# A change to a kernel

A Trainium2 kernel in Tile. Each change is traced through the code before it is run; then its result is given, and at the end why.

## The inputs

From the reference program:

~~~python
D_MODEL = 2048
BATCH = 1
SEQ = 512
DEPTH = 2
N_MIXERS = 2
NORM_EPS = 1e-6
ATT_HEADS = 16
ATT_HEAD_DIM = 128
ATT_WIDTH = ATT_HEADS * ATT_HEAD_DIM
IDX_HEADS = 16
IDX_HEAD_DIM = 64
TOPK_MAX = 256
Q_BLOCK = 128
A_IN = 4 * ATT_WIDTH + IDX_HEADS * IDX_HEAD_DIM + IDX_HEAD_DIM + IDX_HEADS
REL_BUCKETS = 32
REL_MAX_DIST = 128
SSM_EXPAND = 2
SSM_INNER = SSM_EXPAND * D_MODEL
SSM_HEAD_DIM = 64
SSM_HEADS = SSM_INNER // SSM_HEAD_DIM
SSM_GROUPS = 8
SSM_STATE = 128
SSM_CONV = 4
SSM_CHUNK = 128
SSM_CONV_CH = SSM_INNER + 2 * SSM_GROUPS * SSM_STATE
B_IN = SSM_INNER + SSM_CONV_CH + SSM_HEADS
N_A_LAYERS = (DEPTH + N_MIXERS - 1) // N_MIXERS
N_B_LAYERS = DEPTH // N_MIXERS
kernel_name = "hybrid_dsa_ssd_interleaved"
_drawn_inputs = setup_inputs
def setup_inputs(seed: int = 0) -> dict:
    key = jax.random.key(seed)
    ks = jax.random.split(key, 16)
    f32 = jnp.float32
    x = jax.random.normal(ks[0], (BATCH, SEQ, D_MODEL), f32)
    norm_w = 1.0 + 0.02 * jax.random.normal(ks[1], (DEPTH, D_MODEL), f32)
    a_w_in = jax.random.normal(ks[2], (N_A_LAYERS, D_MODEL, A_IN), f32) * D_MODEL ** -0.5
    a_w_out = jax.random.normal(ks[3], (N_A_LAYERS, ATT_WIDTH, D_MODEL), f32) * ATT_WIDTH ** -0.5
    rel_bias = 0.5 * jax.random.normal(ks[4], (REL_BUCKETS, ATT_HEADS), f32)
    b_w_in = jax.random.normal(ks[5], (N_B_LAYERS, D_MODEL, B_IN), f32) * D_MODEL ** -0.5
    b_conv_w = jax.random.normal(ks[6], (N_B_LAYERS, SSM_CONV, SSM_CONV_CH), f32) * SSM_CONV ** -0.5
    b_conv_b = 0.01 * jax.random.normal(ks[7], (N_B_LAYERS, SSM_CONV_CH), f32)
    dt0 = jnp.exp(jax.random.uniform(ks[8], (N_B_LAYERS, SSM_HEADS), f32,
                                     math.log(1e-3), math.log(1e-1)))
    b_dt_bias = dt0 + jnp.log(-jnp.expm1(-dt0))
    b_a_log = jnp.log(jax.random.uniform(ks[9], (N_B_LAYERS, SSM_HEADS), f32, 1.0, 16.0))
    b_d = 1.0 + 0.1 * jax.random.normal(ks[10], (N_B_LAYERS, SSM_HEADS), f32)
    b_norm_w = 1.0 + 0.02 * jax.random.normal(ks[11], (N_B_LAYERS, SSM_INNER), f32)
    b_w_out = jax.random.normal(ks[12], (N_B_LAYERS, SSM_INNER, D_MODEL), f32) * SSM_INNER ** -0.5
    final_norm_w = 1.0 + 0.02 * jax.random.normal(ks[13], (D_MODEL,), f32)
    return {"x": x, "norm_w": norm_w, "a_w_in": a_w_in, "a_w_out": a_w_out, "rel_bias": rel_bias,
            "b_w_in": b_w_in, "b_conv_w": b_conv_w, "b_conv_b": b_conv_b, "b_dt_bias": b_dt_bias,
            "b_a_log": b_a_log, "b_d": b_d, "b_norm_w": b_norm_w, "b_w_out": b_w_out,
            "final_norm_w": final_norm_w}
def setup_inputs(seed=0):
    import zlib
    import numpy as np
    out = dict(_drawn_inputs(seed))
    spreads = {}
    factors = {'b_conv_b': 5.589, 'b_norm_w': 4.043, 'final_norm_w': 2.774}
    for name, (base, spread) in spreads.items():
        noise = np.random.default_rng([zlib.crc32(name.encode()), seed]).standard_normal(out[name].shape)
        drawn = base * np.exp(spread * noise) if base else spread * noise
        out[name] = __import__('jax').numpy.asarray(drawn.astype(out[name].dtype))
    for name, factor in factors.items():
        out[name] = (out[name] * factor).astype(out[name].dtype)
    return out
~~~

## The kernel

This version passes the check below. Parts that the changes do not touch are left out, as marked.

~~~python
import math
from contextlib import ExitStack
import numpy as np
import concourse.bass as bass
import concourse.tile as tile
from concourse import mybir
from concourse._compat import with_exitstack
F32 = mybir.dt.float32
F32R = mybir.dt.float32r
AF = mybir.ActivationFunctionType
ALU = mybir.AluOpType
AX = mybir.AxisListType.X
P = 128
S = 512
D = 2048
KD = D // P
NB = S // P
HA = 16
HI = 64
TOPK = 128
EPS = 1e-6
INNER = 4096
KI = INNER // P
HB = 64
G = 8
STATE = 128
LEAD = 3
HOP = 2
WARM = 10
NEG = -1e30
FILL = -1e37
GONE = -3e38
C_NW0, C_NW1, C_FW, C_BNW, C_CW, C_CB, C_D = 0, 16, 32, 48, 80, 272, 320
NCOLS = 352
@with_exitstack
def kernel_body(
# ... lines 37 to 45 left out
    wbo: bass.AP,
    cols_in: bass.AP,
    heads_in: bass.AP,
    rel_in: bass.AP,
    onehot_in: bass.AP,
    outT: bass.AP,
):
    nc = tc.nc
    ve, sc, te, gp, sy = nc.vector, nc.scalar, nc.tensor, nc.gpsimd, nc.sync
    const = ctx.enter_context(tc.tile_pool(name="const", bufs=1))
    raw_pool = ctx.enter_context(tc.tile_pool(name="raw", bufs=3))
    slots = ctx.enter_context(tc.tile_pool(name="slots", bufs=86))
    small = ctx.enter_context(tc.tile_pool(name="small", bufs=24))
    banks = ctx.enter_context(tc.tile_pool(name="banks", bufs=4, space=bass.MemoryType.PSUM))
    dram = ctx.enter_context(tc.tile_pool(name="dram", bufs=1, space=bass.MemoryType.DRAM))
    ctx.enter_context(tc.manual_schedule())
    def T(name, dt=F32):
        return slots.tile([P, S], dt, tag="u", name=name)
    def SM(name, n=4):
        return small.tile([P, 4], F32, tag="sm", name=name)[:, :n]
    def PS(name):
        return banks.tile([P, S], F32, tag="s", name=name)
    def PS2(name):
        return late_banks[0].tile([P, 2, S], F32, tag="y", name=name)
    early_banks = [ExitStack()]
    early_banks.append(early_banks[0].enter_context(
        tc.tile_pool(name="banks_a", bufs=4, space=bass.MemoryType.PSUM)))
    late_banks = []
    def PSA(name):
        return early_banks[1].tile([P, S], F32, tag="a", name=name)
    def change_banks():
        early_banks[0].close()
        late_banks.append(ctx.enter_context(tc.tile_pool(name="banks_b", bufs=2, space=bass.MemoryType.PSUM)))
    def f(ap):
        return ap.bitcast(F32)
    def mul(out, a, b):
        ve.tensor_tensor(out=out, in0=a, in1=b, op=ALU.mult)
    def add(out, a, b):
        ve.tensor_tensor(out=out, in0=a, in1=b, op=ALU.add)
    def sub(out, a, b):
        ve.tensor_tensor(out=out, in0=a, in1=b, op=ALU.subtract)
    def split(hi, lo, src):
        sc.copy(out=hi, in_=src)
        yield HOP
        sub(lo, src, f(hi))
    def split_scaled(name, src, col):
        hi, lo = T(name + "h", F32R), T(name + "l", F32R)
        sc.activation(out=hi, in_=src, func=AF.Copy, scale=col)
        yield HOP
        ve.scalar_tensor_tensor(out=lo, in0=src, scalar=col, in1=f(hi), op0=ALU.mult, op1=ALU.subtract)
        return hi, lo
    ones = const.tile([P, P], F32, name="ones")
    ve.memset(ones, 1.0)
    warm = PS("warm")
    for _ in range(WARM):
        te.matmul(warm[:, :P], ones, ones, start=True, stop=True)
    def keep_warm(n):
        w = PS("warm")
        for _ in range(n):
            te.matmul(w[:, :P], ones, ones, start=True, stop=True)
    cols = const.tile([P, NCOLS], F32, name="cols")
    heads = const.tile([HB, 2], F32, name="heads")
    nw0 = const.tile([P, KD], F32, name="nw0")
    sy.dma_start(out=nw0, in_=cols_in[:, C_NW0:C_NW1])
    def cols_load():
        sy.dma_start(out=cols, in_=cols_in)
    def scale_cols():
        ve.tensor_scalar(out=cols[:, C_CW:C_D], in0=cols[:, C_CW:C_D], scalar1=0.5, scalar2=None, op0=ALU.mult)
    def col(base, k):
        if base == C_NW0:
            return nw0[:, k : k + 1]
        return cols[:, base + k : base + k + 1]
    ident = const.tile([P, P], F32, name="ident")
    tri = const.tile([P, P], F32, name="tri")
    cmax = const.tile([P, P], F32, name="cmax")
    m0 = const.tile([P, P], F32, name="m0")
    ve.memset(cmax, 3e38)
    ve.memset(m0, 0.0)
    gp.affine_select(out=ident, in_=ones, pattern=[[1, P]], compare_op=ALU.is_equal, fill=0.0,
                     base=0, channel_multiplier=-1)
    gp.affine_select(out=tri, in_=ones, pattern=[[1, P]], compare_op=ALU.is_ge, fill=0.0,
                     base=0, channel_multiplier=-1)
    gp.affine_select(out=cmax, in_=cmax, pattern=[[-1, P]], compare_op=ALU.is_ge, fill=FILL,
                     base=0, channel_multiplier=1)
    gp.affine_select(out=m0, in_=m0, pattern=[[-1, P]], compare_op=ALU.is_ge, fill=NEG,
                     base=0, channel_multiplier=1)
    rbc = const.tile([P, S], F32, name="rbc")
    rcol = const.tile([P, 4], F32, name="rcol")
    sc.copy(out=rcol, in_=ones[:, :4])
    qscale = const.tile([P, 4], F32, name="qscale")
    iwc = const.tile([P, NB, HA], F32, name="iwc")
    dt_tok = const.tile([P, NB, HB], F32, name="dt_tok")
    aloc = const.tile([P, NB, HB], F32, name="aloc")
    dtd = const.tile([P, 2, HB], F32, name="dtd")
    negA = const.tile([HB, 1], F32, name="negA")
    threads = []
    now = [0]
    def spawn(gen, delay=1):
        threads.append([now[0] + delay, gen])
    def run(gen):
        if gen is not None:
            spawn(gen, 0)
            step_threads()
    def step_threads():
        for th in list(threads):
            while th[0] <= now[0]:
                try:
                    th[0] = now[0] + max(next(th[1]) or 1, 1)
                except StopIteration:
                    threads.remove(th)
                    break
    class Dense:
        def __init__(self, src, ncol, nk, operand, evac, t0=0, t1=S, packed=False, early=None,
                     order=None, keep=(), given=None, bank=None):
            self.bank = bank
            self.order = list(order or range(nk // 4))
            self.keep, self.given = keep, given
            self.src, self.ncol, self.nk, self.operand, self.evac = src, ncol, nk, operand, evac
            self.t0, self.t1, self.packed, self.early = t0, t1, packed, early
            self.raw = {}
            self.w = {}
        def load(self, c, eng=sy):
            r = raw_pool.tile([P, 16 * P], F32, tag="raw", name="raw")
            src = self.src if self.nk == 16 else self.src[c]
            eng.dma_start(out=r[:, : 16 * self.ncol], in_=src.rearrange("p k j -> p (k j)"))
            n = 4 * self.ncol
            for u in range(4):
                self.raw[4 * c + u] = r[:, u * n : (u + 1) * n]
        def split_hi(self, u):
            n = 4 * self.ncol
            if self.given and u in self.given.keep:
                return
            if self.packed:
                w = T("wp", F32R).rearrange("p (k j) -> p k j", k=4)
                self.w[u] = [w[:, :, : self.ncol], w[:, :, self.ncol : 2 * self.ncol], w[:, :, : 2 * self.ncol]]
            else:
                self.w[u] = [T(nm, F32R)[:, :n].rearrange("p (k j) -> p k j", k=4) for nm in ("wh", "wl")]
            sc.copy(out=self.w[u][0], in_=self.raw[u].rearrange("p (k j) -> p k j", k=4))
        def split_lo(self, u):
            if self.given and u in self.given.keep:
                return
            hi, lo = self.w[u][:2]
            sub(lo, self.raw.pop(u).rearrange("p (k j) -> p k j", k=4), f(hi))
        def mm(self, u, kk):
            first = u == self.order[0] and kk == 0
            if first:
                self.acc = self.bank() if self.bank else PS("acc")
            ts, m = slice(self.t0, self.t1), self.ncol
            out = self.acc[:, : self.t1 - self.t0]
            held = self.given.w if self.given and u in self.given.keep else self.w
            w = [a[:, kk] for a in held[u]]
            k = 4 * u + kk
            xh, xl = self.operand(k)
            last = u == self.order[-1] and kk == 3
            if self.packed:
                te.matmul(out[: 2 * m], w[2], xh[:, ts], start=first, stop=last, skip_group_check=True)
                te.matmul(out[:m], w[0], xl[:, ts], start=False, stop=last, skip_group_check=True)
            else:
                te.matmul(out[:m], w[0], xh[:, ts], start=first, stop=False)
                te.matmul(out[:m], w[0], xl[:, ts], start=False, stop=False)
                te.matmul(out[:m], w[1], xh[:, ts], start=False, stop=last)
            if kk == 3 and u not in self.keep:
                del held[u]
            if last:
                run(self.evac(out if self.packed else out[:m]))
    class TokenMajor:
        given, early = None, None
        def __init__(self, src, operand, evac):
            self.src, self.operand, self.evac, self.nk = src, operand, evac, 64
            self.raw, self.w = {}, {}
        def load(self, c, eng=sy):
            r = raw_pool.tile([P, 16 * P], F32, tag="raw", name="raw")
            eng.dma_start(out=r, in_=self.src[c].rearrange("p k j -> p (k j)"))
            for u in range(4):
                self.raw[4 * c + u] = r[:, u * S : (u + 1) * S]
        def split_hi(self, u):
            self.w[u] = [T("wh", F32R), T("wl", F32R)]
            sc.copy(out=self.w[u][0], in_=self.raw[u])
        def split_lo(self, u):
            sub(self.w[u][1], self.raw.pop(u), f(self.w[u][0]))
        def mm(self, u, b):
            if u == 0 and b == 0:
                self.acc = [PSA("vacc") for _ in range(NB)]
            wh, wl = self.w[u]
            xh, xl = self.operand(u)
            bs, out = slice(b * P, (b + 1) * P), self.acc[b]
            te.matmul(out, xh[:, bs], wh, start=u == 0, stop=False)
            te.matmul(out, xh[:, bs], wl, start=False, stop=False)
            te.matmul(out, xl[:, bs], wh, start=False, stop=u == 15)
            if b == NB - 1:
                del self.w[u]
            if u == 15:
                run(self.evac(out, b))
    class FourTiles:
        given, early, nk = None, True, 64
        def __init__(self, src, evacs, t0):
            self.src, self.evacs, self.t0 = src, evacs, t0
            self.raw, self.w = {}, {}
        def load(self, k):
            load_x(k)
            if k < 4:
                self.raw[k] = T("rawu").rearrange("p (t j) -> p t j", t=4)
                sy.dma_start(out=self.raw[k], in_=self.src[:4, :, k].rearrange("t p j -> p t j"))
            elif k % 4 == 0:
                r = raw_pool.tile([P, 16 * P], F32, tag="raw", name="raw").rearrange("p (t k j) -> p t k j", t=4, k=4)
                sy.dma_start(out=r, in_=self.src[:4, :, k : k + 4].rearrange("t p k j -> p t k j"))
                for i in range(4):
                    self.raw[k + i] = r[:, :, i]
        def split_hi(self, k):
            self.x = prep_x(k)
            next(self.x)
            self.w[k] = [T("wh", F32R), T("wl", F32R)]
            sc.copy(out=self.cut(self.w[k][0]), in_=self.raw[k])
        def split_lo(self, k):
            for _ in self.x:
                pass
            hi, lo = self.w[k]
            sub(self.cut(lo), self.raw.pop(k), f(self.cut(hi)))
        def cut(self, w):
            return w.rearrange("p (t j) -> p t j", t=4)
        def mm(self, k, t):
            if k == 0 and t == 0:
                self.acc = [PSA("acc4")[:, : S - self.t0] for _ in range(4)]
            wh, wl = [a[:, t * P : (t + 1) * P] for a in self.w[k]]
            xh, xl = [a[:, self.t0 :] for a in xhl[k]]
            te.matmul(self.acc[t], wh, xh, start=k == 0, stop=False)
            te.matmul(self.acc[t], wh, xl, start=False, stop=False)
            te.matmul(self.acc[t], wl, xh, start=False, stop=k == KD - 1)
            if t == 3:
                del self.w[k]
            if k == KD - 1:
                run(self.evacs[t](self.acc[t]))
    tiles = []
    units = []
    hooks = {}
    def dense(src, ncol, nk, operand, evac, **kw):
        d = Dense(src, ncol, nk, operand, evac, **kw)
        tiles.append(d)
        if d.early is None:
            for u in d.order:
                units.append((d, u))
        return d
    def at_unit(idx, fn):
        hooks.setdefault(idx, []).append(fn)
    def rms_chain(acc, count, want_cols, done):
        ss = PS("ss")
        for b in range(NB):
            te.matmul(ss[:, b : b + 1], acc[:, b * P : (b + 1) * P], ones[:, 0:1], start=True, stop=True)
        r = yield from rsqrt_cols(ss[:, :4], count)
        yield 4
        bc = PS("bc")
        for b in range(NB):
            te.matmul(bc[:, b * P : (b + 1) * P], r[:, b : b + 1].to_broadcast([P, P]), ident,
                      start=True, stop=True)
        ve.tensor_copy(out=rbc, in_=bc)
        if want_cols:
            ve.tensor_copy(out=rcol, in_=r)
        if done:
            done()
    def rsqrt_cols(ss, count):
        n = ss.shape[1]
        v, r, t = SM("v", n), SM("r", n), SM("t", n)
        ve.tensor_scalar(out=v, in0=ss, scalar1=1.0 / count, scalar2=EPS, op0=ALU.mult, op1=ALU.add)
        sc.activation(out=t, in_=v, func=AF.Sqrt)
        yield HOP
        ve.reciprocal(out=r, in_=t)
        mul(t, r, r)
        ve.scalar_tensor_tensor(out=t, in0=t, scalar=-0.5, in1=v, op0=ALU.mult, op1=ALU.mult)
        ve.scalar_tensor_tensor(out=r, in0=t, scalar=1.5, in1=r, op0=ALU.add, op1=ALU.mult)
        return r
    class SquareSum:
        def __init__(self):
            self.acc = None
        def push(self, x):
            q = T("sq")
            sc.activation(out=q, in_=x, func=AF.Square)
            yield HOP
            if self.acc is None:
                self.acc = q
            else:
                add(self.acc, self.acc, q)
    xf, xhl = {}, {}
    def load_x(k):
        xf[k] = T("x")
        sy.dma_start(out=xf[k], in_=xT[k])
    def prep_x(k):
        xhl[k] = yield from split_scaled("x", xf[k], col(C_NW0, k))
    opA = lambda k: xhl[k]
    sum0 = SquareSum()
    def square_x():
        for k in range(KD):
            yield from sum0.push(xf.pop(k))
            yield 1
        yield 4
        yield from rms_chain(sum0.acc, D, True, after_rms0)
    def after_rms0():
        ve.tensor_scalar(out=qscale, in0=rcol, scalar1=P ** -0.5, scalar2=None, op0=ALU.mult)
    bias_scr = dram.tile([HA, P * 385], F32, name="bias_scr")
    def bias_setup():
        rel, oh = T("rel"), T("oh")
        sy.dma_start(out=rel[:32, :HA], in_=rel_in)
        sy.dma_start(out=oh[:32, :384], in_=onehot_in)
        yield 16
        r = PS("r")
        te.matmul(r[:HA, :384], rel[:32, :HA], oh[:32, :384], start=True, stop=True)
        rs, c0 = T("rs"), SM("c0", 1)
        ve.tensor_copy(out=c0[:HA], in_=r[:HA, 0:1])
        ve.tensor_scalar(out=rs[:HA, :384], in0=r[:HA, :384], scalar1=c0[:HA], scalar2=None, op0=ALU.subtract)
        dst = bias_scr.rearrange("h (p m) -> h p m", m=385)[:, :, 0:384]
        for g in range(4):
            sy.dma_start(out=dst[:, 32 * g : 32 * g + 32], in_=rs[:HA, None, :384].to_broadcast([HA, 32, 384]))
            yield 24
    def bias_load(h):
        b = T("bias")
        src = bias_scr[h : h + 1, 127 : 127 + P * 384]
        src = src.rearrange("o (p m) -> (o p) m", m=384)[:, 0:256]
        sy.dma_start(out=b[:, :256], in_=src)
        return b[:, :256]
    iqhl = {}
    ikhl = []
    score = {}
    sel = {}
    def evac_iq(t):
        def go(ps):
            a, b = T("iqa", F32R), T("iqb", F32R)
            for q, h, l in ((a, slice(0, HI), slice(HI, P)), (b, slice(HI, P), slice(0, HI))):
                sc.copy(out=q[h, :384], in_=ps[h])
                yield HOP
                sub(q[l, :384], ps[h], f(q[h, :384]))
            iqhl[t] = (a, b)
        return go
    def evac_idx(ps):
        ik, iw = T("ik"), T("iw")
        mul(ik[:HI], ps[:HI], rbc[:HI])
        mul(iw[HI : HI + HA], ps[HI : HI + HA], rbc[HI : HI + HA])
        hi, la, lb = T("ikh", F32R), T("ikla", F32R), T("iklb", F32R)
        ve.memset(f(la[HI:]), 0.0)
        ve.memset(f(lb[:HI]), 0.0)
        yield 1
        yield from split(hi[:HI], la[:HI], ik[:HI])
        sy.dma_start(out=f(hi[HI:]), in_=f(hi[:HI]))
        sy.dma_start(out=f(lb[HI:]), in_=f(la[:HI]))
        ikhl.extend([hi, la, lb])
        spawn(index_thread(iw), 14)
    def index_thread(iw):
        pt = PS("iwt")
        for b in range(NB):
            te.transpose(pt[:, b * HA : (b + 1) * HA], iw[HI : HI + HA, b * P : (b + 1) * P],
                         ident[HI : HI + HA, HI : HI + HA])
        ve.tensor_tensor(out=iwc, in0=pt[:, : NB * HA].rearrange("p (b h) -> p b h", h=HA),
                         in1=rcol[:, :, None].to_broadcast([P, NB, HA]), op=ALU.mult)
        ve.tensor_scalar(out=iwc, in0=iwc, scalar1=(HA * HI) ** -0.5, scalar2=None, op0=ALU.mult)
        yield 1
        hi, *los = ikhl
        for i in range(1, NB):
            w = (i + 1) * P
            s = T("score")
            score[i] = s
            for h in range(HA):
                q = iqhl[h // 2][h % 2]
                qs = slice((i - 1) * P, i * P)
                ps = PS("dots") if h % 3 == 2 else PSA("dots")
                te.matmul(ps[:, :w], q[:, qs], hi[:, :w], start=True, stop=False)
                te.matmul(ps[:, :w], q[:, qs], los[h % 2][:, :w], start=False, stop=True)
                rl = T("relu")
                yield 1
                sc.activation(out=rl[:, :w], in_=ps[:, :w], func=AF.Relu)
                yield HOP
                if h == 0:
                    ve.tensor_scalar(out=s[:, :w], in0=rl[:, :w], scalar1=iwc[:, i, h : h + 1], scalar2=None,
                                     op0=ALU.mult)
                else:
                    ve.scalar_tensor_tensor(out=s[:, :w], in0=rl[:, :w], scalar=iwc[:, i, h : h + 1],
                                            in1=s[:, :w], op0=ALU.mult, op1=ALU.add)
            dg = s[:, i * P : w]
            ve.tensor_tensor(out=dg, in0=dg, in1=cmax, op=ALU.min)
            spawn(topk_thread(i, w))
        iqhl.clear()
        ikhl.clear()
    def topk_thread(i, w):
        s = score.pop(i)
        for r in range(TOPK // 8):
            m8 = small.tile([P, 8], F32, tag="m8", name="m8")
            ve.max(out=m8, in_=s[:, :w])
            ve.match_replace(out=s[:, :w], in_to_replace=m8, in_values=s[:, :w], imm_value=GONE)
            yield i + 1
        ve.tensor_scalar(out=s[:, :w], in0=s[:, :w], scalar1=-2e38, scalar2=NEG, op0=ALU.is_gt, op1=ALU.mult)
        sel[i] = s
    silu_g, o_wait, og, oghl = {}, {}, {}, {}
    qhl, khl, vhl, bias_t = {}, {}, {}, {}
    def silu_from(ps, out):
        zr, t = T("zr"), T("th")
        ve.scalar_tensor_tensor(out=zr, in0=ps, scalar=0.5, in1=rbc, op0=ALU.mult, op1=ALU.mult)
        yield 1
        sc.activation(out=t, in_=zr, func=AF.Tanh)
        yield HOP
        ve.scalar_tensor_tensor(out=out, in0=t, scalar=1.0, in1=zr, op0=ALU.add, op1=ALU.mult)
    def evac_g(h):
        def go(ps):
            s = T("silug")
            yield from silu_from(ps, s)
            if h in o_wait:
                o = o_wait.pop(h)
                mul(o, o, s)
                og[h] = o
            else:
                silu_g[h] = s
        return go
    def evac_q(h):
        def go(ps):
            hi, lo = T("qh", F32R), T("ql", F32R)
            bias_t[h] = bias_load(h)
            yield from split(hi, lo, ps)
            qhl[h] = (hi, lo)
        return go
    def evac_k(h):
        def go(ps):
            kf, hi, lo = T("kf"), T("kh", F32R), T("kl", F32R)
            mul(kf, ps, rbc)
            yield 1
            yield from split(hi, lo, kf)
            k0 = T("k0", F32R)[:, : 2 * P]
            yield 1
            yield from split(k0[:, :P], k0[:, P:], kf[:, :P])
            khl[h] = (hi, lo, k0)
            spawn(head_thread(h), 3)
        return go
    def evac_v(grp):
        def go(ps, b):
            hi, lo = T("vh", F32R), T("vl", F32R)
            vhl[grp, b] = (hi, lo)
            sc.activation(out=hi, in_=ps, func=AF.Copy, scale=rcol[:, b : b + 1])
            yield HOP
            ve.scalar_tensor_tensor(out=lo, in0=ps, scalar=rcol[:, b : b + 1], in1=f(hi), op0=ALU.mult,
                                    op1=ALU.subtract)
        return go
    def head_thread(h):
# ... lines 483 to 485 left out
        la, lb, lc = T("la"), T("lb"), T("lc")
        prob = {3: la, 0: lb[:, :P], 2: lb[:, P:], 1: lc[:, : 2 * P]}
        for grp in ((3,), (2,), (1, 0)):
            ps = PS("sps")
            for i in grp:
                w = (i + 1) * P
                o = ps[:, :w]
# ... lines 493 to 500 left out
            yield 2
            for i in grp:
                w = (i + 1) * P
                o = ps[:, :w] if i else ps[:, 256 : 256 + P]
                l = prob[i]
                nm, sm = SM("nm", 1), SM("sm", 1)
                ve.scalar_tensor_tensor(out=l[:, :w], in0=o, scalar=qscale[:, i : i + 1],
                                        in1=(sel[i][:, :w] if i else m0), op0=ALU.mult, op1=ALU.add)
                if i == 0:
                    ve.scalar_tensor_tensor(out=l[:, :P], in0=ps[:, 256 + P :], scalar=qscale[:, :1], in1=l[:, :P],
                                            op0=ALU.mult, op1=ALU.add)
                if i:
                    add(l[:, w - 2 * P : w], l[:, w - 2 * P : w], bias)
                else:
                    add(l[:, :P], l[:, :P], bias[:, P:])
                yield 1
                ve.tensor_reduce(out=nm, in_=l[:, :w], op=ALU.max, axis=AX, negate=True)
                yield 1
                sc.activation(out=l[:, :w], in_=l[:, :w], func=AF.Exp, bias=nm, accum_out=sm)
                yield HOP
                ve.reciprocal(out=sm, in_=sm)
                ve.tensor_scalar(out=l[:, :w], in0=l[:, :w], scalar1=sm, scalar2=None, op0=ALU.mult)
            yield 1
        yield 2
        pt = {}
        for grp in ((2, 3), (1,), (0,)):
            ps = PS("ptp")
            n = 0
            hi, lo = T("pth", F32R), T("ptl", F32R)
            for j in grp:
                for i in range(j, NB):
                    te.transpose(ps[:, n + (i - j) * P : n + (i - j + 1) * P],
                                 prob[i][:, j * P : (j + 1) * P], ident)
                w = (NB - j) * P
                pt[j] = (hi[:, n : n + w], lo[:, n : n + w])
                n += w
            yield 2
            if 3 in grp:
                pt[3] = hi[:, 2 * P :]
                sc.copy(out=hi[:, :n], in_=ps[:, :n])
                yield HOP
                sub(lo[:, : 2 * P], ps[:, : 2 * P], f(hi[:, : 2 * P]))
                sub(hi[:, n:], ps[:, 2 * P : n], f(hi[:, 2 * P : n]))
            else:
                yield from split(hi[:, :n], lo[:, :n], ps[:, :n])
            yield 1
        yield 3
        o, o3 = PS("av"), PS("av3")
        for j in range(NB):
            hs = slice((h % 4) * P, (h % 4 + 1) * P)
            vh, vl = vhl[h // 4, j]
            if j == NB - 1:
                te.matmul(o3[:, : 2 * P], vh[:, hs], pt[j], start=True, stop=False)
                te.matmul(o3[:, :P], vl[:, hs], pt[j][:, :P], start=False, stop=True)
                if h % 4 == 3:
                    del vhl[h // 4, j]
                break
            ph, pl = pt[j]
            te.matmul(o[:, j * P :], vh[:, hs], ph, start=j == 0, stop=False, skip_group_check=True)
            te.matmul(o[:, j * P :], vh[:, hs], pl, start=False, stop=False, skip_group_check=True)
            te.matmul(o[:, j * P :], vl[:, hs], ph, start=False, stop=j == NB - 2, skip_group_check=True)
            if h % 4 == 3:
                del vhl[h // 4, j]
        res = T("og")
        yield 2
        t3 = T("t3")[:, : 2 * P]
        sc.copy(out=t3, in_=o3[:, : 2 * P])
        yield HOP
        add(t3[:, :P], t3[:, :P], t3[:, P:])
        add(o[:, 3 * P :], o[:, 3 * P :], t3[:, :P])
        if h in silu_g:
            mul(res, o, silu_g.pop(h))
            og[h] = res
        else:
            sc.copy(out=res, in_=o)
            o_wait[h] = res
    def og_convert_thread():
        for h in range(HA):
            while h not in og:
                yield 1
            x = og.pop(h)
            hi, lo = T("ogh", F32R), T("ogl", F32R)
            yield from split(hi, lo, x)
            oghl[h] = (hi, lo)
        sel.clear()
    x1_scr = dram.tile([KD, P, S], F32, name="x1_scr")
    xres, x1hl = {}, {}
    sum1 = SquareSum()
    def res_load(src, j):
        xres[j] = T("xres")
        sy.dma_start(out=xres[j], in_=src[j])
    def evac_oa(j):
        def go(ps):
            x1 = xres.pop(j)
            add(x1, x1, ps)
            sy.dma_start(out=x1_scr[j], in_=x1)
            if j + 2 < KD:
                res_load(xT, j + 2)
            if j < KD - 1:
                yield 1
            x1hl[j] = yield from split_scaled("x1", x1, col(C_NW1, j))
            yield from sum1.push(x1)
            if j == KD - 1:
                oghl.clear()
                spawn(rms_chain(sum1.acc, D, False, None), 8)
        return go
    r_scr = dram.tile([HB, 768], F32, name="r_scr")
    dt_ready = [False]
    def evac_dt(ps):
        H = slice(0, HB)
        v, v2 = T("dtv")[H], T("dtl")[H]
        sc.copy(out=v2, in_=ps[HB:])
        yield HOP
        add(v, v2, ps[H])
        mul(v, v, rbc[H])
        yield 2
        ve.tensor_scalar(out=v, in0=v, scalar1=heads[:, 0:1], scalar2=None, op0=ALU.add)
        a, u, z, w, pz = T("a")[H], T("uu")[H], T("z")[H], T("w")[H], T("pz")[H]
        yield 1
        sc.activation(out=a, in_=v, func=AF.Abs)
        yield 1
        sc.activation(out=u, in_=a, func=AF.Exp, scale=-1.0)
        yield HOP
        ve.tensor_scalar(out=z, in0=u, scalar1=2.0, scalar2=None, op0=ALU.add)
        for c in range(2 * NB):
            yield 2
            ve.reciprocal(out=w[:, c * 64 : (c + 1) * 64], in_=z[:, c * 64 : (c + 1) * 64])
# ... lines 628 to 631 left out
        ve.tensor_scalar(out=pz, in0=w, scalar1=1.0 / 15, scalar2=1.0 / 13, op0=ALU.mult, op1=ALU.add)
# ... lines 633 to 637 left out
        ve.tensor_scalar(out=v, in0=v, scalar1=0.0, scalar2=None, op0=ALU.max)
        yield 3
        dt = T("dt")[H]
        ve.scalar_tensor_tensor(out=dt, in0=pz, scalar=2.0, in1=v, op0=ALU.mult, op1=ALU.add)
        sc.activation(out=negA, in_=heads[:, 1:2], func=AF.Exp)
        yield HOP
        ve.tensor_scalar(out=negA, in0=negA, scalar1=-1.0, scalar2=None, op0=ALU.mult)
        ad, one = a, u
        ve.tensor_scalar(out=ad, in0=dt, scalar1=negA, scalar2=None, op0=ALU.mult)
        ve.memset(one, 1.0)
        yield 3
        scans = []
        for c in range(NB):
            t = T("scan")[H]
            n = S - c * P
            ve.tensor_tensor_scan(out=t[:, :n], data0=one[:, :n], data1=ad[:, c * P :], initial=0.0,
                                  op0=ALU.mult, op1=ALU.add)
            scans.append(t)
            yield 2
        r0, r1, r2, r3 = scans
        for o, src in ((0, r0[:, : 2 * P]), (256, r2[:, : 2 * P]), (512, r1[:, :P]), (640, r3[:, :P])):
            sy.dma_start(out=r_scr[:, o : o + src.shape[1]], in_=src)
        yield 8
        pt = PS("dtp")
        for c in range(NB):
            te.transpose(pt[:, c * HB : (c + 1) * HB], dt[:, c * P : (c + 1) * P], ident[H, H])
            te.transpose(pt[:, 256 + c * HB : 256 + (c + 1) * HB], scans[c][:, :P], ident[H, H])
        yield 2
        ve.tensor_copy(out=dt_tok, in_=pt[:, :256].rearrange("p (c h) -> p c h", h=HB))
        ve.tensor_copy(out=aloc, in_=pt[:, 256:].rearrange("p (c h) -> p c h", h=HB))
        end = PS("end")
        for c, last in ((0, 2 * P - 1), (1, P - 1)):
            te.matmul(end[:, c * HB : (c + 1) * HB], scans[c][:, last : last + 1].to_broadcast([HB, P]), ident[H, H],
                      start=True, stop=True)
        yield 2
        ve.tensor_tensor(out=dtd, in0=end[:, : 2 * HB].rearrange("p (c h) -> p c h", h=HB), in1=aloc[:, :2],
                         op=ALU.subtract)
        yield 1
        sc.activation(out=dtd, in_=dtd, func=AF.Exp)
        yield HOP
        ve.tensor_tensor(out=dtd, in0=dtd, in1=dt_tok[:, :2], op=ALU.mult)
        dt_ready[0] = True
# ... lines 680 to 686 left out
        sc.activation(out=hh, in_=rw, func=AF.Identity, scale=col(C_CW, 4 * ct + 3), bias=col(C_CB, ct))
# ... lines 688 to 693 left out
        sc.activation(out=t, in_=hh, func=AF.Tanh)
        yield HOP
        ve.scalar_tensor_tensor(out=out, in0=t, scalar=1.0, in1=hh, op0=ALU.add, op1=ALU.mult)
# ... lines 697 to 733 left out
        ve.tensor_tensor(out=cut(cba)[:, 0:4:2], in0=cut(pa)[:, 0:4:2], in1=tri2, op=ALU.mult)
        sc.copy(out=cut(cba)[:, 1:4:2], in_=cut(pa)[:, 1:4:2])
        cbl = T("cbl")
        sc.copy(out=cut(cbl)[:, :2], in_=cut(pb)[:, 1:4:2])
        yield 2
        add(cut(cbl)[:, :2], cut(cbl)[:, :2], cut(pb)[:, 0:4:2])
        ve.tensor_tensor(out=cut(cbb)[:, :2], in0=cut(cbl)[:, :2], in1=tri2, op=ALU.mult)
        yield 2
        pt = PS("bt")
# ... lines 743 to 749 left out
    def evac_x(p):
        def go(ps):
            v = T("xs")
            yield from conv_silu(ps, p, v)
            xs[p] = v
        return go
    def evac_z(p):
        def go(ps):
            v = T("zs")
            yield from silu_from(ps, v)
            zs[p] = v
            yield from try_yg(p)
        return go
    yg_scr = dram.tile([KI, P, S], F32, name="yg_scr")
    sum2 = SquareSum()
    SPILL = 24
    def try_yg(p):
        if p in zs and p in yy:
            y = yy.pop(p)
            mul(y, y, zs.pop(p))
            if p < SPILL:
                sy.dma_start(out=yg_scr[p], in_=y)
                yg[p] = None
            else:
                yg[p] = y
            yield 1
            yield from sum2.push(y)
    def bc_load(p):
        ts = []
        for m in range(3):
            t = T("bc")
            src = r_scr[2 * p : 2 * p + 2, 256 * m : 256 * (m + 1)]
            sy.dma_start(out=t.rearrange("p (e l) -> p e l", e=2), in_=src[None].to_broadcast([P, 2, 256]))
            ts.append(t)
        bcl[p] = ts
    heads2 = lambda a: a.rearrange("p (c e d) -> p c e d", e=2, d=64)
    xst, sth = {}, {}
    def xst_make(p):
        xst[p] = PS("xst")
        for c in range(NB):
            te.transpose(xst[p][:, c * P : (c + 1) * P], xs[p][:, c * P : (c + 1) * P], ident)
# ... lines 791 to 795 left out
        ps = xst.pop(p)
# ... lines 797 to 799 left out
        ve.tensor_tensor(out=heads2(v), in0=heads2(ps), in1=dt_tok[:, :, hs, None].to_broadcast([P, NB, 2, 64]),
                         op=ALU.mult)
        ve.tensor_tensor(out=heads2(d2), in0=heads2(ps[:, :256]),
                         in1=dtd[:, :, hs, None].to_broadcast([P, 2, 2, 64]), op=ALU.mult)
# ... lines 804 to 818 left out
        hi, lo = T("xd2h", F32R), T("xd2l", F32R)
# ... lines 820 to 832 left out
    def yoff_make(p):
        sh, sl, ch, cl = sth.pop(p)
        yo = PS("yo")
        for e in range(2):
            o, es = yo[:, 256 * e : 256 * e + 256], slice(e * P, (e + 1) * P)
            te.matmul(o, sh[:, es], ch[:, 256:], start=True, stop=False)
            te.matmul(o, sh[:, es], cl[:, 256:], start=False, stop=False)
            te.matmul(o, sl[:, es], ch[:, 256:], start=False, stop=True)
        return yo
    BLOCK = (0, 2, None)
# ... lines 843 to 859 left out
        sc.activation(out=t, in_=t, func=AF.Exp, scale=-1.0)
        yield HOP
        ve.tensor_tensor(out=t3, in0=t3, in1=cb[:, None, :].to_broadcast([P, 2, 256]), op=ALU.mult)
# ... lines 863 to 928 left out
    PACE = 11
# ... lines 930 to 958 left out
    def yg_reload(p):
        if yg[p] is None:
            ygr[p] = T("ygr")
            sy.dma_start(out=ygr[p], in_=yg_scr[p])
        else:
            ygr[p] = yg[p]
    def yg_convert(p):
        yghl[p] = yield from split_scaled("yg", ygr.pop(p), col(C_BNW, p))
    x2 = {}
    sum3 = SquareSum()
    def residual_ob(t, ps, j, ts):
        mul(t, ps, rbc[:, ts])
        add(t, t, xres[j][:, ts])
    def evac_ob(j):
        def go(ps):
            t = half_of_two() if j >= KD - 5 else T("x2")
            residual_ob(t, ps, j, slice(0, S))
            del xres[j]
            if j + 2 < KD:
                res_load(x1_scr, j + 2)
            yield 1
            yield from sum3.push(t)
            sc.activation(out=t, in_=t, func=AF.Copy, scale=col(C_FW, j))
            x2[j] = t
        return go
    def evac_last(half):
        def go(ps):
            j = KD - 1
            ts = slice(256 * half, 256 * half + 256)
            if half == 0:
# ... lines 989 to 993 left out
            sc.activation(out=t, in_=t, func=AF.Copy, scale=col(C_FW, j))
            yield HOP if half else 6
            ss = PS("ss")
            for sq, base in ((sum3.acc, ts.start), (q, 0)):
                if half and sq is q:
                    keep_warm(4)
                for b in range(2):
                    te.matmul(ss[:, b : b + 1], sq[:, base + b * P : base + (b + 1) * P], ones[:, 0:1],
                              start=sq is sum3.acc and b == 0, stop=sq is q, skip_group_check=True)
            if half:
                keep_warm(4)
            r = yield from rsqrt_cols(ss[:, :2], D)
            yield 1 if half else 6
            bc = PS("bc")
            for b in range(2):
                te.matmul(bc[:, b * P : (b + 1) * P], r[:, b : b + 1].to_broadcast([P, P]), ident,
                          start=True, stop=True)
            rf = T("rf")[:, :256]
            if not half:
                sc.copy(out=rf, in_=bc[:, :256])
                yield 1
            for j in range(0, KD, 2):
                o = T("out")
                for e in range(2):
                    mul(o[:, 256 * e : 256 * e + 256], x2[j + e][:, ts],
                        bc[:, :256] if half and j + e < KD - 5 else rf)
                if half and j == 0:
                    sc.copy(out=rf, in_=bc[:, :256])
                sy.dma_start(out=outT[j : j + 2, :, ts].rearrange("j p l -> p j l"),
                             in_=o.rearrange("p (j l) -> p j l", j=2))
                yield 1 if half else 2
        return go
    def mark():
        return len(units)
    both = []
    def half_of_two():
        if not both:
            a = PS2("acc2")
            both.extend([a[:, 0], a[:, 1]])
        return both.pop(0)
    first = FourTiles(wa, [evac_iq(t) for t in range(4)], P)
    for k in range(KD):
        units.append((first, k))
    for t in range(4, 8):
        dense(wa[t], P, 16, opA, evac_iq(t), t0=P)
    dense(wai, 80, 16, opA, evac_idx)
    for h in range(12):
        dense(wa[8 + h], P, 16, opA, evac_g(h))
    for h in range(HA):
        if h % 4 == 0:
            d = TokenMajor(wav[h // 4], opA, evac_v(h // 4))
            tiles.append(d)
            for u in range(16):
                units.append((d, u))
        bank = (lambda: PSA("acca")) if h % 4 in (1, 2) else None
        dense(wa[24 + 2 * h], P, 16, opA, evac_q(h), bank=bank)
        dense(wa[25 + 2 * h], P, 16, opA, evac_k(h), bank=bank)
    u_fill_a = mark()
    for h in range(12, HA):
        dense(wa[8 + h], P, 16, opA, evac_g(h))
    u_out_a = mark()
    for j in range(KD):
        dense(wao[j], P, 16, lambda k: oghl[k], evac_oa(j))
    u_b = mark()
# ... lines 1058 to 1071 left out
    u_out_b = mark()
    for j in range(KD - 1):
        dense(wbo[j], P, 32, opO, evac_ob(j))
    first_half = dense(wbo[KD - 1], P, 32, opO, evac_last(0), t1=256, keep=(4, 5, 6, 7))
    dense(wbo[KD - 1], P, 32, opO, evac_last(1), t0=256, order=range(7, -1, -1), given=first_half)
    u_end = mark()
    at_unit(36, lambda: spawn(bias_setup(), 0))
# ... lines 1079 to 1081 left out
    at_unit(u_b - 16, change_banks)
    at_unit(u_b - 4, lambda: sy.dma_start(out=heads, in_=heads_in))
    at_unit(u_b, lambda: spawn(ssd_thread(), 1))
    EARLY = 18
    def convert_thread():
# ... lines 1087 to 1090 left out
        for p in range(KI):
            while p >= EARLY and now[0] < 4 * (u_out_b - 3):
                yield 1
            while p not in yg:
                yield 1
            while nxt < KI and nxt in yg and nxt <= p + 3:
                yg_reload(nxt)
                nxt += 1
            spawn(yg_convert(p), 0)
            if p < EARLY:
                yield 4
            else:
                yield 1
    at_unit(u_out_b - 24, lambda: spawn(convert_thread(), 0))
    at_unit(u_out_b + 5, lambda: spawn(rms_chain(sum2.acc, INNER, False, x1hl.clear), 0))
    at_unit(u_out_b + 1, lambda: [res_load(x1_scr, j) for j in range(2)])
    chunks = [(d, c) for d in tiles if d.early is None for c in range(1 if d.given else d.nk // 16)]
    nxt_chunk = [0]
    def load_next(eng=sy):
        if nxt_chunk[0] < len(chunks):
            d, c = chunks[nxt_chunk[0]]
            d.load(c, eng)
            nxt_chunk[0] += 1
    def split_now(i):
        d, u = units[i]
        d.split_hi(u)
        d.split_lo(u)
    for k in range(KD):
        first.load(k)
        if k == 11:
            cols_load()
    for _ in range(3):
        load_next()
    for i in range(LEAD):
        split_now(i)
    at_unit(20, scale_cols)
    for i in range(u_end):
        j = i + LEAD
        for kk in range(4):
            now[0] = 4 * i + kk
            if j < u_end and kk == 0:
                units[j][0].split_hi(units[j][1])
            if j < u_end and kk == 2:
                units[j][0].split_lo(units[j][1])
                if units[j][1] % 4 == 3 and units[j][0].early is None and not units[j][0].given:
                    load_next()
            if kk == 0:
                for fn in hooks.get(i, []):
                    fn()
            step_threads()
            units[i][0].mm(units[i][1], kk)
    now[0] += 1
# ... lines 1143 to 1145 left out
def _rel_onehot():
    n = np.maximum(255 - np.arange(384), 0)
    nf = np.maximum(n, 1).astype(np.float32)
    large = 16 + (np.log(nf / np.float32(16)) / np.float32(math.log(8.0)) * np.float32(16)).astype(np.int32)
    bucket = np.where(n < 16, n, np.minimum(large, 31))
    return (bucket[None, :] == np.arange(32)[:, None]).astype(np.float32)
def _tiled(w):
    k, n = w.shape
    return np.ascontiguousarray(w.reshape(k // P, P, n // P, P).transpose(2, 1, 0, 3))
def _cols(v):
    return np.ascontiguousarray(v.reshape(-1, P).T)
def kernel(**inputs):
# ... lines 1158 to 1163 left out
    a = v["a_w_in"][0]
    w = HA * P
    qk = _np.stack([a[:, i * w : (i + 1) * w].reshape(D, HA, P) for i in range(2)], axis=2)
    main = _np.concatenate([a[:, 4 * w : 4 * w + 1024], a[:, 3 * w : 4 * w], qk.reshape(D, 2 * w)], axis=1)
    wv = a[:, 2 * w : 3 * w].reshape(4, 4, P, 4, S)
# ... lines 1169 to 1173 left out
    arrays = {
        "xT": _np.ascontiguousarray(v["x"][0].T).reshape(KD, P, S),
        "wa": _tiled(main),
        "wav": _np.ascontiguousarray(wv.transpose(3, 0, 2, 1, 4)),
        "wai": _np.ascontiguousarray(idx.reshape(KD, P, 80).transpose(1, 0, 2)),
        "wao": _tiled(v["a_w_out"][0]),
        "wb": _tiled(b[:, :nb]),
        "wbd": _np.ascontiguousarray(b[:, nb:].reshape(KD, P, HB).transpose(1, 0, 2)),
        "wbo": _np.ascontiguousarray(
            v["b_w_out"][0].reshape(2, KD, P, KD, P).transpose(3, 0, 2, 1, 4)),
        "cols": _np.ascontiguousarray(_np.concatenate(
            [_cols(v["norm_w"][0]), _cols(v["norm_w"][1]), _cols(v["final_norm_w"]), _cols(v["b_norm_w"][0]),
             conv_w, _cols(v["b_conv_b"][0]), _cols(dexp)], axis=1)),
        "heads": _np.ascontiguousarray(_np.stack([v["b_dt_bias"][0], v["b_a_log"][0]], axis=1)),
        "rel": _np.ascontiguousarray(v["rel_bias"]),
        "onehot": _rel_onehot(),
    }
    nc = _bacc.Bacc("TRN2", target_bir_lowering=False, num_devices=1)
    args = [nc.dram_tensor(n, x.shape, _mybir.dt.from_np(x.dtype), kind="ExternalInput").ap()
            for n, x in arrays.items()]
    args.append(nc.dram_tensor("out_0_dram", (KD, P, S), F32, kind="ExternalOutput").ap())
# ... lines 1195 to 1200 left out
~~~

## The check

Each version is built for the chip and then run in the instruction-level simulator with its race detector on. The run must end, and the outputs must be finite and agree with the reference within bounds. A version can fail by a data race, a semaphore race, a deadlock, NaN or inf, wrong values, a read of memory that it has not written, or a refusal by the build. The simulator fills memory that was never written with NaN and refuses most reads of bytes that still belong to an earlier tile. Tile gives a tile its slot at its first write; tiles of one tag take their slots in the order in which the code first writes them, while other ready work may be reordered; a deadlock over slots is found when the kernel is built.

## Change 1, to the kernel above

~~~diff
--- before.py
+++ after.py
@@ -106,7 +106,7 @@
     cols = const.tile([P, NCOLS], F32, name="cols")
     heads = const.tile([HB, 2], F32, name="heads")
     nw0 = const.tile([P, KD], F32, name="nw0")
-    sy.dma_start(out=nw0, in_=cols_in[:, C_NW0:C_NW1])
+    sc.dma_start(out=nw0, in_=cols_in[:, C_NW0:C_NW1])
     def cols_load():
         sy.dma_start(out=cols, in_=cols_in)
     def scale_cols():
@@ -131,7 +131,7 @@
                      base=0, channel_multiplier=1)
     rbc = const.tile([P, S], F32, name="rbc")
     rcol = const.tile([P, 4], F32, name="rcol")
-    sc.copy(out=rcol, in_=ones[:, :4])
+    ones_r = const.tile([P, P], F32R, name="ones_r")
     qscale = const.tile([P, 4], F32, name="qscale")
     iwc = const.tile([P, NB, HA], F32, name="iwc")
     dt_tok = const.tile([P, NB, HB], F32, name="dt_tok")
@@ -245,7 +245,7 @@
             load_x(k)
             if k < 4:
                 self.raw[k] = T("rawu").rearrange("p (t j) -> p t j", t=4)
-                sy.dma_start(out=self.raw[k], in_=self.src[:4, :, k].rearrange("t p j -> p t j"))
+                sc.dma_start(out=self.raw[k], in_=self.src[:4, :, k].rearrange("t p j -> p t j"))
             elif k % 4 == 0:
                 r = raw_pool.tile([P, 16 * P], F32, tag="raw", name="raw").rearrange("p (t k j) -> p t k j", t=4, k=4)
                 sy.dma_start(out=r, in_=self.src[:4, :, k : k + 4].rearrange("t p k j -> p t k j"))
@@ -292,11 +292,15 @@
         for b in range(NB):
             te.matmul(ss[:, b : b + 1], acc[:, b * P : (b + 1) * P], ones[:, 0:1], start=True, stop=True)
         r = yield from rsqrt_cols(ss[:, :4], count)
-        yield 4
+        dg, dh, dl = T("dg"), T("dgh", F32R), T("dgl", F32R)
+        ve.tensor_tensor(out=dg.rearrange("p (b j) -> p b j", j=P), in0=ident[:, None, :].to_broadcast([P, NB, P]),
+                         in1=r[:, :, None].to_broadcast([P, NB, P]), op=ALU.mult)
+        yield 1
+        yield from split(dh, dl, dg)
+        yield 1
         bc = PS("bc")
-        for b in range(NB):
-            te.matmul(bc[:, b * P : (b + 1) * P], r[:, b : b + 1].to_broadcast([P, P]), ident,
-                      start=True, stop=True)
+        te.matmul(bc, ones_r, dh, start=True, stop=False)
+        te.matmul(bc, ones_r, dl, start=False, stop=True)
         ve.tensor_copy(out=rbc, in_=bc)
         if want_cols:
             ve.tensor_copy(out=rcol, in_=r)
@@ -346,8 +350,14 @@
         sy.dma_start(out=rel[:32, :HA], in_=rel_in)
         sy.dma_start(out=oh[:32, :384], in_=onehot_in)
         yield 16
+        relh, rell, ohr = T("relh", F32R)[:32, :HA], T("rell", F32R)[:32, :HA], T("ohr", F32R)[:32, :384]
+        sc.copy(out=ones_r, in_=ones)
+        sc.copy(out=ohr, in_=oh[:32, :384])
+        yield from split(relh, rell, rel[:32, :HA])
+        yield 1
         r = PS("r")
-        te.matmul(r[:HA, :384], rel[:32, :HA], oh[:32, :384], start=True, stop=True)
+        te.matmul(r[:HA, :384], relh, ohr, start=True, stop=False)
+        te.matmul(r[:HA, :384], rell, ohr, start=False, stop=True)
         rs, c0 = T("rs"), SM("c0", 1)
         ve.tensor_copy(out=c0[:HA], in_=r[:HA, 0:1])
         ve.tensor_scalar(out=rs[:HA, :384], in0=r[:HA, :384], scalar1=c0[:HA], scalar2=None, op0=ALU.subtract)
@@ -523,27 +533,31 @@
             yield 1
         yield 2
         pt = {}
-        for grp in ((2, 3), (1,), (0,)):
-            ps = PS("ptp")
-            n = 0
-            hi, lo = T("pth", F32R), T("ptl", F32R)
-            for j in grp:
-                for i in range(j, NB):
-                    te.transpose(ps[:, n + (i - j) * P : n + (i - j + 1) * P],
-                                 prob[i][:, j * P : (j + 1) * P], ident)
-                w = (NB - j) * P
-                pt[j] = (hi[:, n : n + w], lo[:, n : n + w])
-                n += w
+        for run_of in (((2, 3), (1,)), ((0,),)):
+            done = []
+            for grp in run_of:
+                ps = PS("ptp")
+                n = 0
+                hi, lo = T("pth", F32R), T("ptl", F32R)
+                for j in grp:
+                    for i in range(j, NB):
+                        te.transpose(ps[:, n + (i - j) * P : n + (i - j + 1) * P],
+                                     prob[i][:, j * P : (j + 1) * P], ident)
+                    w = (NB - j) * P
+                    pt[j] = (hi[:, n : n + w], lo[:, n : n + w])
+                    n += w
+                done.append((grp, ps, n, hi, lo))
             yield 2
-            if 3 in grp:
-                pt[3] = hi[:, 2 * P :]
-                sc.copy(out=hi[:, :n], in_=ps[:, :n])
-                yield HOP
-                sub(lo[:, : 2 * P], ps[:, : 2 * P], f(hi[:, : 2 * P]))
-                sub(hi[:, n:], ps[:, 2 * P : n], f(hi[:, 2 * P : n]))
-            else:
-                yield from split(hi[:, :n], lo[:, :n], ps[:, :n])
-            yield 1
+            for grp, ps, n, hi, lo in done:
+                if 3 in grp:
+                    pt[3] = hi[:, 2 * P :]
+                    sc.copy(out=hi[:, :n], in_=ps[:, :n])
+                    yield HOP
+                    sub(lo[:, : 2 * P], ps[:, : 2 * P], f(hi[:, : 2 * P]))
+                    sub(hi[:, n:], ps[:, 2 * P : n], f(hi[:, 2 * P : n]))
+                else:
+                    yield from split(hi[:, :n], lo[:, :n], ps[:, :n])
+                yield 1
         yield 3
         o, o3 = PS("av"), PS("av3")
         for j in range(NB):
@@ -1115,7 +1129,9 @@
         d, u = units[i]
         d.split_hi(u)
         d.split_lo(u)
-    for k in range(KD):
+    first.load(0)
+    sc.copy(out=rcol, in_=ones[:, :4])
+    for k in range(1, KD):
         first.load(k)
         if k == 11:
             cols_load()
~~~

### Trace

1. The hunks in order.
 - `nw0` load moves from `sy` to `sc`; same tile, same source columns 0:16.
 - `rcol`'s first copy leaves the const section; a new const tile `ones_r` [P, P] F32R is declared.
 - The `rawu` loads for k < 4 move from `sy` to `sc`, tag "u".
 - `rms_chain`: new `dg`, `dh`, `dl` (tag "u", [P, 512]); four transposing broadcasts become two matmuls of `ones_r` with `dh` and `dl` into bank `bc`.
 - `bias_setup`: new `relh`, `rell`, `ohr` (tag "u"); `ones_r` is written here; `r` comes from two F32R matmuls.
 - `head_thread`: `ptp` groups (2,3) and (1,) are transposed together, then split; (0,) follows alone. PSUM tag "s".
 - The start loop: `first.load(0)`, then the `rcol` copy, then k = 1..15.

2. DMA queue moves. Could `nw0` or `rawu` be read before they land? `prep_x` reads `nw0` through `col(C_NW0, k)`, and `split_hi` reads `self.raw[k]`. Both are whole tiles with a traced write before a traced read, so the framework places the semaphore waits whichever engine issues. A plain copy from ACT is an HWDGE copy, as the Trainium skill's DMA page states. Neither casts. Closed.

3. `rcol`. Is it read before the moved copy? `first.load(0)` calls `load_x(0)` and the `rawu` DMA; neither reads `rcol`. Its readers, `after_rms0`, `index_thread` and `evac_v`, run inside the unit loop. `ones` is memset earlier. Closed.

4. Arithmetic in `rms_chain`. `dg[p, b*128+j] = ident[p, j] * r[p, b]`; with an all-ones stationary operand, `bc[m, b*128+j]` = sum over p = `r[j, b]`. The old form gave the sum of `r[p, b] * ident[p, j]`, the same. Shapes: `ident[:, None, :]` to [P, 4, 128], `r[:, :, None]` to [P, 4, 128], output 512 columns, one 2 KiB bank. `start=True` on the first and `start=False` on the second form one group. `dl` carries the residue of `dh`. The values match, provided `ones_r` holds ones.

5. Who writes `ones_r`, and when is it first read? The only printed writer is `sc.copy(out=ones_r, in_=ones)` in `bias_setup`. It stands after `yield 16`. The name is new with this diff, so no unchanged left-out line can write it under that name.
 The thread is started by `at_unit(36, lambda: spawn(bias_setup(), 0))`. Hooks of unit 36 run at kk = 0 with `now[0] = 4 * 36 = 144`. The following `step_threads` runs the body up to `yield 16`, so the thread resumes at 160. The copy is therefore traced at tick 160, unit 40.

6. The first reader is the `rms_chain` at the end of `square_x`. Its spawning hook is not printed (the lines after the `at_unit(36` line are left out). Can its time be bounded by printed code?
 Units: `first` gives 16 (0..15). Tiles 4..7 have nk = 16, so `range(nk // 4)` gives 4 units each: 16..31. `dense(wai, 80, 16, opA, evac_idx)` takes 32..35.
 Its last `mm` is at i = 35, kk = 3, `now[0] = 143`. `run(self.evac(...))` spawns with delay 0 and steps the threads at once, so the first lines of `evac_idx` are traced at 143: `mul(ik[:HI], ps[:HI], rbc[:HI])`.
 `rbc` is a const tile and its first writer is `ve.tensor_copy(out=rbc, in_=bc)` in `rms_chain`. No earlier memset of it is printed. The unchanged kernel passes and needs correct normalising values here, so the first `rms_chain` must be traced up to the `rbc` copy by tick 143 in the old code.

7. Does the new chain move later than 160 by its own added yields? Old delay after `rsqrt_cols`: `yield 4`. New: `yield 1`, then `split`'s `yield HOP` = 2, then `yield 1`, also 4 in total. The `bc` matmuls and the `rbc` copy keep their old ticks, at or before 143.
 So `te.matmul(bc, ones_r, dh, start=True, stop=False)` is traced at least 17 ticks before `sc.copy(out=ones_r, in_=ones)`.

8. Could the scheduler put the copy first? Dependencies follow the traced order: a read and a later write give a write-after-read edge, so the copy waits for the matmul, not the other way. The framework does not infer that the later value was meant. `ones_r` has received no write when PE reads it. No hook can reorder this, since both ticks come from Python control flow. The read is of bytes that were never written, and a tile gets its slot only at first write. This is a certain failure.

9. `bias_setup`'s new operands. `relh`, `rell` [32, 16] and `ohr` [32, 384] are written before the matmuls, within the traced thread. The one-hot is exact in F32R and `relh + rell` rebuilds `rel`. Partitions 0..31 on both sides, output 16 rows of 384 columns in one bank. `sc.copy` and `sub` write SBUF. Legal.

10. `head_thread` regroup. `run_of` first trip: grp (2,3): j = 2 transposes i = 2, 3 into columns 0:256, j = 3 into 256:384, n = 384. grp (1,): 3 transposes, n = 384. Second trip: grp (0,): n = 512. `done` keeps each `ps`, `n`, `hi`, `lo`, so `pt[3] = hi[:, 2 * P :]` still names the right tile. Indices match.
 Banks: two `ptp` tiles of tag "s" (4 slots) are now alive together. The second is last read after 2 + 2 + 1 + 2 = 7 ticks. Could other threads take four more first writes in that window and close a slot cycle? A dense tile takes a bank every 16 ticks, and the q and k tiles of heads with h % 4 in (1, 2) use tag "a" instead. Parts of `head_thread` are left out, so the full interleaving cannot be formed. This stays a lesser doubt, and lies far after unit 40.

11. Space. Const grows by 512 bytes per partition for `ones_r`. Tag "u" stays at 86 slots; `rms_chain` adds three short-lived tiles and `bias_setup` three. No pool grows otherwise.

12. Weighing. The slot pressure of step 10 is possible only. The read of `ones_r` in the first `rms_chain`, at or before tick 143 with its only write at tick 160, is certain on every schedule. NaN would follow from the same bytes if the read were let through, but the fault itself is the unwritten read. The forecast is a failure by a read of memory never written.

Verdict before the run: it reads memory that it has not written, or goes out of bounds (chance of passing: 4 in 100).

### Result

The version read memory that it had not written, or went out of bounds.

~~~text
RuntimeError: Attempt to read data for sbuf tensor ones_r_110 (id: 16) accessed memory that's uninitialized
~~~

## Trying a fix

Steps 5 to 8 found this fault: the message's `ones_r_110` is the `ones_r` read in the first `rms_chain` before tick 143, written only at tick 160. The repair must write it before every reader, so its copy joins `rcol`'s in the start code.

~~~diff
--- before.py
+++ after.py
@@ -352,5 +352,4 @@
         yield 16
         relh, rell, ohr = T("relh", F32R)[:32, :HA], T("rell", F32R)[:32, :HA], T("ohr", F32R)[:32, :384]
-        sc.copy(out=ones_r, in_=ones)
         sc.copy(out=ohr, in_=oh[:32, :384])
         yield from split(relh, rell, rel[:32, :HA])
@@ -1132,4 +1131,5 @@
     first.load(0)
     sc.copy(out=rcol, in_=ones[:, :4])
+    sc.copy(out=ones_r, in_=ones)
     for k in range(1, KD):
         first.load(k)
~~~

The copy now stands after the memset of `ones` and before the unit loop, so every `rms_chain` reads written ones. Its source and destination are const tiles of 512 bytes per partition, and no slot is added. The run of ACT gains nothing but an earlier copy. What remains is a fault that the first one hid; it is possible but less likely than a pass. Chance of passing: 84 in 100.

The patched version passed the check.

The run confirms that an early write of `ones_r` removes the unwritten read, and no slot deadlock showed; the patched version was not run on a chip. The patch cures the fault, because the broadcast now multiplies by real ones. It gives up no part of the change: `bias_setup` wrote `ones_r` but never read it. The bound from step 6 is that the first read is traced at tick 143 or before, not strictly before it. The regrouping of `ptp` passed with the rest but was not tested alone.

## Why change 1 failed

The deciding rule is the check's stated one: a version fails by a read of memory that it has not written. Dependencies follow the traced order, so a later write cannot supply an earlier read. Before the change the broadcast took `ident` as its second operand, filled in the setup code ahead of every thread.

The failing version was not run on a chip. By the code, the first chain's `bc`, and so `rbc`, would be made from whatever the bytes of `ones_r` held, while `rcol` is copied from `r` and does not depend on them.

The trace in hindsight. Steps 5, 6 and 7 decided it, and they hold. The hook that spawns `square_x` is left out; step 6 bounded its time through the read of `rbc` in `evac_idx`, and the result agrees with that bound. Step 10's doubt about two `ptp` banks held together concerned lines partly left out. The patched version keeps that regrouping and passes, so that doubt is settled for the check.

To carry over. When a new constant tile is filled inside a delayed thread, compare the point at which that write is traced with the first read of the tile anywhere in the code; the write must be traced first. A latest possible first read that still precedes the write proves the fault; to show safety, the earliest possible read must come after the write. In a version known to pass, an unprinted spawn time can be bounded by a later consumer of the thread's result.
